# A change to a kernel

A Trainium2 kernel in Tile. Each change is traced through the code before it is run; then its result is given, and at the end why.

## The inputs

From the reference program:

~~~python
D_MODEL = 1024
BATCH = 1
SEQ = 512
DEPTH = 1
CHUNK = 64
CONV_CH = D_MODEL
CONV_WIDTH = 31
SG_WIDTH = D_MODEL
SG_HEADS = 8
SG_HEAD_DIM = SG_WIDTH // SG_HEADS
SG_BLOCK = 128
N_GROUPS = 4
EXPERTS_PER_GROUP = 8
N_EXPERTS = N_GROUPS * EXPERTS_PER_GROUP
TOP_K = 2
D_EXPERT = D_MODEL // 2
EXPERT_BLOCK = 256
IN_COLS = 2 * CONV_CH + 2 * SG_WIDTH + 2 * D_MODEL
EPS = 1e-6
kernel_name = "hybrid_conformer_gmlp_hmoe_block"
_drawn_inputs = setup_inputs
def setup_inputs(seed: int = 0) -> dict:
    key = jax.random.key(seed)
    ks = jax.random.split(key, 28)
    L, D = DEPTH, D_MODEL
    nrm = lambda k, shape, s: jax.random.normal(k, shape, jnp.float32) * s
    return {
        "x": nrm(ks[0], (BATCH, SEQ, D), 1.0),
        "norm_mix_g": 1.0 + nrm(ks[1], (L, D), 0.02),
        "w_in": nrm(ks[2], (L, D, IN_COLS), D ** -0.5),
        "b_in": nrm(ks[3], (L, IN_COLS), 0.02),
        "conv_w": nrm(ks[4], (L, CONV_WIDTH, CONV_CH), CONV_WIDTH ** -0.5),
        "conv_b": nrm(ks[5], (L, CONV_CH), 0.02),
        "conv_ln_g": 1.0 + nrm(ks[6], (L, CONV_CH), 0.02),
        "conv_ln_b": nrm(ks[7], (L, CONV_CH), 0.02),
        "w_conv_out": nrm(ks[8], (L, CONV_CH, D), CONV_CH ** -0.5),
        "b_conv_out": nrm(ks[9], (L, D), 0.02),
        "sg_ln_g": 1.0 + nrm(ks[10], (L, SG_WIDTH), 0.02),
        "sg_ln_b": nrm(ks[11], (L, SG_WIDTH), 0.02),
        "w_sg": nrm(ks[12], (L, SG_HEADS, SG_BLOCK, SG_BLOCK), SG_BLOCK ** -0.5),
        "b_sg": 1.0 + nrm(ks[13], (L, SG_HEADS, SG_BLOCK), 0.02),
        "w_sg_out": nrm(ks[14], (L, SG_WIDTH, D), SG_WIDTH ** -0.5),
        "b_sg_out": nrm(ks[15], (L, D), 0.02),
        "w_out": nrm(ks[16], (L, D, D), D ** -0.5),
        "b_out": nrm(ks[17], (L, D), 0.02),
        "norm_ffn_g": 1.0 + nrm(ks[18], (L, D), 0.02),
        "w_router_group": nrm(ks[19], (L, D, N_GROUPS), D ** -0.5),
        "b_router_group": nrm(ks[20], (L, N_GROUPS), 0.01),
        "w_router_expert": nrm(ks[21], (L, D, N_EXPERTS), D ** -0.5),
        "b_router_expert": nrm(ks[22], (L, N_EXPERTS), 0.01),
        "w_expert_gate": nrm(ks[23], (L, N_EXPERTS, D, D_EXPERT), D ** -0.5),
        "w_expert_up": nrm(ks[24], (L, N_EXPERTS, D, D_EXPERT), D ** -0.5),
        "w_expert_down": nrm(ks[25], (L, N_EXPERTS, D_EXPERT, D), D_EXPERT ** -0.5),
        "norm_final_g": 1.0 + nrm(ks[26], (D,), 0.02),
    }
def setup_inputs(seed=0):
    import zlib
    import numpy as np
    out = dict(_drawn_inputs(seed))
    spreads = {}
    factors = {'conv_ln_g': 17.69,
     'conv_ln_b': 19.413,
     'b_conv_out': 13.057,
     'sg_ln_g': 23.862,
     'sg_ln_b': 22.137,
     'b_sg': 21.276,
     'b_router_group': 34.952,
     'b_router_expert': 23.284,
     'norm_final_g': 7.834,
     'conv_b': 2.85,
     'b_sg_out': 8.0,
     'b_out': 7.282,
     'norm_ffn_g': 6.158}
    for name, (base, spread) in spreads.items():
        noise = np.random.default_rng([zlib.crc32(name.encode()), seed]).standard_normal(out[name].shape)
        drawn = base * np.exp(spread * noise) if base else spread * noise
        out[name] = __import__('jax').numpy.asarray(drawn.astype(out[name].dtype))
    for name, factor in factors.items():
        out[name] = (out[name] * factor).astype(out[name].dtype)
    return out
~~~

## The kernel

This version passes the check below. Parts that the changes do not touch are left out, as marked.

~~~python
from contextlib import ExitStack
import numpy as np
import concourse.bass as bass
import concourse.tile as tile
from concourse import mybir
F32 = mybir.dt.float32
FR = mybir.dt.float32r
I32 = mybir.dt.int32
F16 = mybir.dt.float16
AF = mybir.ActivationFunctionType
ALU = mybir.AluOpType
AX = mybir.AxisListType
PSUM = bass.MemoryType.PSUM
DRAM = bass.MemoryType.DRAM
T, D, NB, KT, H, CW = 512, 1024, 4, 8, 8, 31
NE, NG, EPG, DE = 32, 4, 8, 512
NCH = 36
NS, NBIG, DEEP = 2, 17, 2
ORDER = "sb" * 3 + "sbb" * 6 + "s" * 6
EPS = 1e-6
PAD = CW - 1
BIG = 1.0e30
(V_BA1, V_BA2, V_BU, V_BGB, V_BGA, V_BCO, V_BSO, V_CB, V_CG, V_CBB, V_SG, V_SB) = range(12)
R_GM, R_BV, R_GF, R_BO, R_GN, R_BS, R_BR = (0, 1024, 2048, 3072, 4096, 5120, 6144)
ROWS = 6144 + 36
def pack(x, norm_mix_g, w_in, b_in, conv_w, conv_b, conv_ln_g, conv_ln_b, w_conv_out, b_conv_out,
# ... lines 27 to 32 left out
    def proj(w):
        return w[0].reshape(KT, 128, 8, 128).transpose(2, 1, 0, 3)
    def chunk(t0, t1):
        return np.concatenate([t0, t1], axis=2).reshape(128, 2048)
# ... lines 37 to 49 left out
    cw = a["conv_w"][0].reshape(CW, 8, 128).transpose(2, 1, 0).reshape(128, 8 * CW)
    wr = np.concatenate([a["w_router_group"][0], a["w_router_expert"][0]], axis=1)
    wr = wr.reshape(KT, 128, 36).transpose(1, 0, 2).reshape(128, KT * 36)
    cst = np.concatenate([np.stack(vs).transpose(2, 0, 1).reshape(128, 96), cw, wr], axis=1)
    rows = np.concatenate([a["norm_mix_g"][0], bi[3].reshape(-1), a["norm_ffn_g"][0], a["b_out"][0],
                           a["norm_final_g"], a["b_sg"][0].reshape(-1), a["b_router_group"][0],
                           a["b_router_expert"][0]])[None]
    wsg = a["w_sg"][0].transpose(2, 0, 1).reshape(128, 1024)
    gu = np.stack([a["w_expert_gate"][0], a["w_expert_up"][0]], axis=1).reshape(NE, 2, 2, 4, 128, DE)
    gu = gu.transpose(0, 2, 4, 1, 3, 5).reshape(NE, 2, 128, 4096)
    dn = a["w_expert_down"][0].reshape(NE, 1, 4, 128, D).transpose(0, 1, 3, 2, 4).reshape(NE, 1, 128, 4096)
    wexp = np.concatenate([gu, dn], axis=1)
    return {"x": a["x"][0], "wmix": np.stack(ch), "cst": cst, "rows": rows, "wsg": wsg, "wexp": wexp}
def body(tc, nc, d, out, dbg=None):
    es = ExitStack()
    pe, act, dve, pool, sp = nc.tensor, nc.scalar, nc.vector, nc.gpsimd, nc.sync
    dbg = dbg or {}
    x, wmix, cst, rows, wsg, wexp = (d[k] for k in ("x", "wmix", "cst", "rows", "wsg", "wexp"))
    def mk(name, bufs=1, **k):
        return es.enter_context(tc.tile_pool(name=name, bufs=bufs, **k))
    keep = mk("keep")
    mp, mq = ExitStack(), ExitStack()
    big = mq.enter_context(tc.tile_pool(name="big", bufs=3))
    wsp = mq.enter_context(tc.tile_pool(name="wsp", bufs=3))
    stg = mq.enter_context(tc.tile_pool(name="stg", bufs=2))
    tmp = mp.enter_context(tc.tile_pool(name="tmp", bufs=2, side="right"))
    ddr = mk("ddr", space=DRAM)
    es.enter_context(tc.manual_schedule())
    h2d = ddr.tile([T, D], F32, name="h2d")
    yd = ddr.tile([2 * T, D], F32, name="yd")
    ident = keep.tile([128, 128], F32, name="ident")
    cs = keep.tile([128, 96 + 8 * CW + KT * 36], F32, name="cs")
    eps = keep.tile([128, 1], F32, name="eps")
    vec = lambda v, j: cs[:, v * 8 + j:v * 8 + j + 1]
    cw = lambda j, t: cs[:, 96 + j * CW + t:96 + j * CW + t + 1]
    wr = cs[:, 96 + 8 * CW:].rearrange("p (k c) -> p k c", k=KT)
    def rowb(c0, n):
        return bass.AP(tensor=rows.tensor, offset=rows.offset + c0, ap=[[0, 128], [1, n]])
    def rsqrt(dst, v, tmp, scale=1.0):
        act.activation(dst, v, AF.Sqrt, bias=eps, scale=scale)
        dve.tensor_scalar(tmp, v, scale, EPS, ALU.mult, ALU.add)
        dve.reciprocal(dst, dst)
        dve.scalar_tensor_tensor(tmp, dst, -0.5, tmp, ALU.mult, ALU.mult)
        dve.tensor_tensor(tmp, tmp, dst, ALU.mult)
        dve.scalar_tensor_tensor(dst, tmp, 1.5, dst, ALU.add, ALU.mult)
    ps = mk("ps", 6, space=PSUM)
    ps2 = mk("ps2", 2, space=PSUM)
    def acc():
        return ps.tile([128, 512], F32, name="acc", tag="acc")
    def aux():
        return ps2.tile([128, 512], F32, name="aux", tag="aux")
    F, HI, LO = {}, {}, {}
    def stage(i):
        if i < NCH:
            F[i] = stg.tile([128, 2048], F32, name=f"f{i}", tag="f")
            sp.dma_start(F[i], wmix[i])
    def split_into(i, src, np_, he=None):
        HI[i] = wsp.tile([128, 2048], FR, name=f"hi{i}", tag="hi")
        LO[i] = wsp.tile([128, 2048], FR, name=f"lo{i}", tag="lo")
        if he is None:
            act.activation(HI[i], src, AF.Copy)
        else:
            he.tensor_copy(HI[i], src)
        n = 2048 - np_
# ... lines 114 to 116 left out
        if np_:
            pool.tensor_tensor(LO[i][:, n:], src[:, n:], h[:, n:], ALU.subtract)
    def split(i, np_=1024, he=None):
        if i < NCH:
            split_into(i, F[i], np_, he)
    def w3(i):
        r = lambda t: t.rearrange("p (k c) -> p k c", k=KT)
        return r(HI[i]), r(LO[i])
    xs = big.tile([128, NB, D], F32, name="xs", tag="st")
    gr = tmp.tile([1, D], F32, name="gr", tag="wg", bufs=1)
# ... lines 127 to 135 left out
    vali = keep.tile([128, 8], F32, name="vali")
    slot = keep.tile([128, 128], F32, name="slot")
    i8 = keep.tile([128, 8], F32, name="i8")
    for t_, pat, base, mul in ((vali, [[128, 8]], 1, 1), (slot, [[1, 128]], 0, 0), (i8, [[1, 8]], 0, 0)):
        pool.iota(t_, pattern=pat, base=base, channel_multiplier=mul, allow_small_or_imprecise_dtypes=True)
    dve.tensor_scalar(ident, slot, 1.0, vali[:, 0:1], ALU.add, ALU.is_equal)
    desc = keep.tile([128, NE], F32, name="desc")
    pool.iota(desc, pattern=[[-1, NE]], base=NE, channel_multiplier=0, allow_small_or_imprecise_dtypes=True)
    dve.tensor_scalar(desc, desc, 1.0 / 64, None, ALU.mult)
    kre, kce, hf01 = (keep.tile([128, n], F32, name=q) for q, n in (("kre", NE), ("kce", 2), ("hf01", 1)))
# ... lines 146 to 151 left out
    ones = keep.tile([128, 128], F32, name="ones")
    pool.memset(ones, 1.0)
    gp = [aux(), aux()]
    for hf in range(2):
        pe.matmul(gp[hf], ones[:1], gr[:, hf * 512:hf * 512 + 512], start=True, stop=True)
    tri16 = keep.tile([128, 128], F16, name="tri16")
    ones16 = keep.tile([128, 128], F16, name="ones16")
    ecol = keep.tile([NE, 128], F16, name="ecol")
# ... lines 160 to 162 left out
    st = tmp.tile([128, 3 * NB + 1], F32, name="st1", tag="st1", bufs=1)
    act.activation(st[:, 3 * NB:], eps, AF.Sqrt)
    hT = big.tile([128, 2, KT, T], FR, name="hT", tag="st")
    cv = big.tile([128, 2, KT, T], F32, name="cv", tag="st")
    cA, cY = cv[:, 0], cv[:, 1]
    def evac_hl(hi, lo, p):
        act.activation(hi, p, AF.Copy)
        dve.tensor_tensor(lo, p, hi.bitcast(F32), ALU.subtract)
    def head_a(b):
        sq = tmp.tile([128, D], F32, name="sq", tag="bv", bufs=1)
        act.activation(sq, xs[:, b], AF.Square, accum_out=st[:, b:b + 1])
        rsqrt(st[:, NB + b:NB + b + 1], st[:, b:b + 1], st[:, 2 * NB + b:2 * NB + b + 1], 1.0 / D)
    def head_s(b):
        for hf in range(2):
            xx = xs[:, b, hf * 512:hf * 512 + 512]
            dve.scalar_tensor_tensor(xx, xx, st[:, NB + b:NB + b + 1], gp[hf], ALU.mult, ALU.mult)
    def head_b(b):
        for hf in range(2):
            p = acc()
            for k in range(4):
                kk = hf * 4 + k
                pe.transpose(p[:, k * 128:(k + 1) * 128], xs[:, b, kk * 128:(kk + 1) * 128], ident)
            pv = p.rearrange("p (k t) -> p k t", k=4)
            evac_hl(hT[:, 0, hf * 4:hf * 4 + 4, b * 128:(b + 1) * 128],
                    hT[:, 1, hf * 4:hf * 4 + 4, b * 128:(b + 1) * 128], pv)
# ... lines 188 to 191 left out
    head_s(1)
    split(0, 1024, pool)
    head_b(1)
    head_a(2)
# ... lines 196 to 199 left out
    SC = {}
    brb = keep.tile([128, 36], F32, name="brb")
    gfp = keep.tile([128, 8], F32, name="gfp")
    def spatial_load():
        sp.dma_start(brb, rowb(R_BR, 36))
        sp.dma_start(gfp, bass.AP(tensor=rows.tensor, offset=rows.offset + R_GF, ap=[[1, 128], [128, 8]]))
        dve.tensor_tensor(wr, wr, gfp.unsqueeze(2).to_broadcast([128, KT, 36]), ALU.mult)
        SC["wg"] = tmp.tile([128, H, 128], F32, name="wg", tag="wg", bufs=1)
        sp.dma_start(SC["wg"], wsg.rearrange("p (h q) -> p h q", h=H))
        pool.memset(SC["wg"][64:128, :, 0:64], 0.0)
        SC["bv"] = tmp.tile([128, D], F32, name="bv", tag="bv", bufs=1)
        sp.dma_start(SC["bv"], rowb(R_BV, D))
        SC["TT"] = tmp.tile([128, H, 128], F32, name="TT", tag="TT", bufs=1)
        sp.dma_start(SC["TT"], rowb(R_BS, D).rearrange("p (h q) -> p h q", h=H))
    def spatial():
        wg, TT = SC["wg"], SC["TT"]
        for hf in range(2):
            p = aux()
            pe.matmul(p, ones, wg[:, hf * 4:hf * 4 + 4], start=True, stop=True)
            for k in range(4):
                h = hf * 4 + k
                dve.scalar_tensor_tensor(TT[:, h], p[:, k * 128:(k + 1) * 128], vec(V_SB, h), TT[:, h],
                                         ALU.mult, ALU.add)
    bg, BI = [], [0]
    def run_bg(n):
        for _ in range(n):
            live = [q for q in bg if q]
            if not live:
                return
            i = BI[0] % min(len(live), 2)
            live[i].pop(0)()
            BI[0] += 1
    bgp = []
    def run_bgp(n):
        for _ in range(min(n, len(bgp))):
            bgp.pop(0)()
    def taps_pool(j):
        def tap(s_):
            def f():
                q = tmp.tile([128, T], F32, name="q", tag="sgt")
                t = PAD - s_
                if s_ == 0:
                    act.activation(cY[:, j], cA[:, j], AF.Identity, scale=cw(j, t), bias=vec(V_CB, j))
                else:
                    act.activation(q[:, s_:], cA[:, j, :T - s_], AF.Copy, scale=cw(j, t))
                    pool.tensor_tensor(cY[:, j, s_:], cY[:, j, s_:], q[:, s_:], ALU.add)
            return f
        for t in range(CW):
            bgp.append(tap(t))
    def taps(j):
        def tap(s_):
            def f():
                t = PAD - s_
                if s_ == 0:
                    dve.tensor_scalar(cY[:, j], cA[:, j], cw(j, t), vec(V_CB, j), ALU.mult, ALU.add)
                else:
                    dve.scalar_tensor_tensor(cY[:, j, s_:], cA[:, j, :T - s_], cw(j, t), cY[:, j, s_:],
                                             ALU.mult, ALU.add)
            return f
        bg.append([tap(t) for t in range(CW)])
    def mm_feat(p, hi, lo, mv):
        n = 0
        for k in range(KT):
            for w, m in ((hi, 0), (hi, 1), (lo, 0)):
                pe.matmul(p, w[:, k], mv[:, m, k], start=n == 0, stop=n == 3 * KT - 1)
                n += 1
    def mm_tok(p, hi, lo, mv, b):
        n = 0
        bs = slice(b * 128, (b + 1) * 128)
        for k in range(KT):
            for w, m in ((hi, 0), (lo, 0), (hi, 1)):
                pe.matmul(p[:, :256], mv[:, m, k, bs], w[:, k], start=n == 0, stop=n == 3 * KT - 1)
                n += 1
    def pre(i):
        split(i + 2, 1024 if i < 1 else 2048)
        stage(i + 4)
    def unit_a(i):
        j = i
        hi, lo = w3(i)
        p1, p2 = acc(), acc()
        if i == 0:
            def part(b, n, w, m):
                bs = slice(b * 256, (b + 1) * 256)
                for p, c in ((p1, 0), (p2, 128)):
                    for k in range(KT):
                        pe.matmul(p[:, bs], w[:, k, c:c + 128], hT[:, m, k, bs], start=n + k == 0,
                                  stop=n == 2 and k == KT - 1)
            for b in range(2):
                part(b, 0, hi, 0)
# ... lines 289 to 294 left out
            pre(i)
        else:
            pre(i)
            mm_feat(p1, hi[:, :, :128], lo[:, :, :128], hT)
            mm_feat(p2, hi[:, :, 128:], lo[:, :, 128:], hT)
        run_bg(14)
        run_bgp(5)
        sg = tmp.tile([128, T], F32, name="sg", tag="sg")
        act.activation(sg, p2, AF.Sigmoid, bias=vec(V_BA2, j))
        dve.scalar_tensor_tensor(cA[:, j], p1, vec(V_BA1, j), sg, ALU.add, ALU.mult)
        taps(j) if j > 1 else taps_pool(j)
        if i == 0:
            stage(3)
        if i == 1:
            spatial_load()
        if i == 6:
            spatial()
    V = keep.tile([128, NB, D], F32, name="V", tag="X")
    vst = tmp.tile([128, NB, 2, 6], F32, name="vst", tag="vst", bufs=1)
    vmv = tmp.tile([128, NB, 2], F32, name="vmv", tag="vmv", bufs=1)
    vrs = tmp.tile([128, 2, NB], F32, name="vrs", tag="vrs", bufs=1)
    def unit_v(i):
        c = i - 8
        hi, lo = w3(i)
        pre(i)
        for b in range(NB):
            p = acc()
            mm_tok(p, hi, lo, hT, b)
            run_bg(2)
            run_bgp(1)
            vv = V[:, b, c * 256:(c + 1) * 256]
            dve.tensor_tensor(vv, p[:, :256], SC["bv"][:, c * 256:(c + 1) * 256], ALU.add)
            act.activation(vv, vv, AF.Gelu)
            if c % 2:
                dve.bn_stats(vst[:, b, c // 2], V[:, b, (c // 2) * 512:(c // 2) * 512 + 512])
        if c == 3:
            for b in range(NB):
                dve.bn_aggr(vmv[:, b], vst[:, b])
            rsqrt(vrs[:, 0], vmv[:, :, 1], vrs[:, 1])
            for b in range(NB):
                dve.tensor_scalar(V[:, b], V[:, b], vmv[:, b, 0:1], vrs[:, 0, b:b + 1], ALU.subtract, ALU.mult)
    def evac_s(hl, j, s):
        act.activation(hl[:, 0, j], s, AF.Copy)
        dve.tensor_tensor(hl[:, 1, j], s, hl[:, 0, j].bitcast(F32), ALU.subtract)
    S = {}
    UU = {}
    def unit_u(i):
        hi, lo = w3(i)
        pre(i)
        if i == 12:
            S["s"] = big.tile([128, 2, KT, T], FR, name="sT", tag="st")
        for q in range(2):
# ... lines 347 to 351 left out
            u = tmp.tile([128, T], F32, name="u", tag="sg")
# ... lines 353 to 356 left out
    def unit_s(i):
        for q in range(2):
# ... lines 359 to 363 left out
            s1 = tmp.tile([128, NB, 128], F32, name="s1", tag="s1")
# ... lines 365 to 370 left out
    SG = {}
    def unit_g(i, vb):
        hi, lo = w3(i)
        pre(i)
        for q in range(2):
            j = ((i - 16) % 8 // 2) * 2 + q
            p = acc()
            mm_feat(p, hi[:, :, q * 128:q * 128 + 128], lo[:, :, q * 128:q * 128 + 128], hT)
            if i == 16 and q == 0:
                unit_s(15)
            run_bg(8)
            SG[j] = tmp.tile([128, T], F32, name="sgt", tag="sgt")
            act.activation(SG[j], p, AF.Sigmoid, bias=vec(vb, j))
    def unit_yb(i):
# ... lines 385 to 388 left out
        if i == 17:
            S["mB"] = keep.tile([128, KT, T], F32, name="mB", tag="X")
# ... lines 391 to 396 left out
    def unit_ya(i):
        hi, lo = w3(i)
        pre(i)
        if i == 25:
            S["m"] = big.tile([128, 2, KT, T], FR, name="mT", tag="st")
        for q in range(2):
# ... lines 403 to 405 left out
            m = tmp.tile([128, T], F32, name="m", tag="s1")
# ... lines 407 to 409 left out
    def colsum(src):
        p = aux()
        for k in range(KT):
            g = 32 * (k % 4)
            pe.matmul(p[g:g + 32], ones[:, :32], src[:, k], start=k < 4, stop=k >= 4, skip_group_check=True)
        q = tmp.tile([128, T], F32, name="cs", tag="s1")
        act.activation(q, p, AF.Copy, scale=1.0 / 32)
        return q
    def colsum2(q):
        p = aux()
        pe.matmul(p, ones, q, start=True, stop=True)
        return p
    def conv_ln_mean():
        run_bg(1000)
        run_bgp(100)
        S["q"] = colsum(cY)
    def conv_ln_d():
        p = colsum2(S["q"])
        for k in range(KT):
            dve.scalar_tensor_tensor(cY[:, k], p, -1.0 / D, cY[:, k], ALU.mult, ALU.add)
            act.activation(cA[:, k], cY[:, k], AF.Square)
    def conv_ln_var():
        S["q"] = colsum(cA)
    def conv_ln_z():
        p = colsum2(S["q"])
        r = tmp.tile([128, 2, T], F32, name="crs", tag="bv", bufs=1)
        rsqrt(r[:, 0], p, r[:, 1], 1.0 / D)
        for k in range(KT):
            dve.tensor_tensor(cY[:, k], cY[:, k], r[:, 0], ALU.mult)
            act.activation(cY[:, k], cY[:, k], AF.Silu, bias=vec(V_CBB, k), scale=vec(V_CG, k))
    def conv_ln_out():
        S["y"] = big.tile([128, 2, KT, T], FR, name="yT", tag="st")
        for k in range(KT):
            evac_s(S["y"], k, cY[:, k])
# ... lines 444 to 460 left out
    def dump(name, t):
        if name in dbg:
            sp.dma_start(dbg[name], t)
    mp.close()
    m1 = es.enter_context(tc.tile_pool(name="m1", bufs=1, side="right", reuse_waits="tile"))
    X2 = keep.tile([128, NB, D], F32, name="X2", tag="X")
    rbo = m1.tile([128, D], F32, name="rbo", tag="rbo")
# ... lines 468 to 474 left out
    scr = m1.tile([128, D], F32, name="scr", tag="rbo")
    cused = [0]
    def kt_(shape, name, dt=F32):
        n = int(np.prod(shape)) * (1 if dt == F16 else 2)
        c = cused[0]
        if c + n > 2 * (96 + 8 * CW):
            return keep.tile([128] + shape, dt, name=name)
        cused[0] += n
        v = cs[:, c // 2:(c + n) // 2]
        v = v if dt == F32 else v.bitcast(dt)
        names = "abcd"[:len(shape)]
        return v.rearrange(f"p ({' '.join(names)}) -> p {' '.join(names)}", **dict(zip(names, shape)))
    def bc(t, n):
        return t.unsqueeze(len(t.shape)).to_broadcast(list(t.shape) + [n])
    ss, sr, LG = kt_([NB, 4], "ss"), kt_([3, NB], "sr"), kt_([NB, 36], "LG")
    gmx, V8, rk = kt_([NB], "gmx"), kt_([NB, 8], "V8"), kt_([8], "rk")
    A = kt_([2, NB, NE], "A", F16)
# ... lines 492 to 497 left out
    def out_mm(c, b):
        hi, lo = w3(32 + c)
        p = acc()
        mm_tok(p, hi, lo, S["m"], b)
        xx = X2[:, b, c * 256:(c + 1) * 256]
        dve.tensor_tensor(xx, p[:, :256], xx, ALU.add)
        act.activation(p[:, 256:], xx, AF.Square, accum_out=ss[:, b, c:c + 1])
    xTs = {}
    def out_tr(c, b):
        p = aux()
        for k in range(2):
            pe.transpose(p[:, k * 128:(k + 1) * 128], X2[:, b, (2 * c + k) * 128:(2 * c + k + 1) * 128], ident)
        xTs[c, b] = xT = m1.tile([128, 256], F32, name="x2T", tag=("xh", "xl")[(b + c) % 2])
        act.activation(xT, p[:, :256], AF.Copy)
    def out_logits(c, b):
        xT = xTs[c, b]
        for k in range(2):
            pe.matmul(lgp[:, b * 36:b * 36 + 36], xT[:, k * 128:(k + 1) * 128], wr[:, 2 * c + k],
                      start=(c, b, k) == (0, 0, 0), stop=c == 3 and k == 1, skip_group_check=True)
    def scratch(b):
        o = 512 * (b % 2)
        t = [scr[:, o + q * NE:o + q * NE + NE] for q in range(4)]
        ov = scr[:, o + 128:o + 128 + NE].bitcast(F16).rearrange("p (j e) -> p j e", j=2)
        oh = scr[:, o + 256:o + 384].bitcast(F16).rearrange("p (j e) -> p j e", j=2)
        return t, ov, oh
    def route_norm(b):
        bs = slice(b, b + 1)
        dve.tensor_reduce(sr[:, 0, bs], ss[:, b], AX.X, ALU.add)
        rsqrt(sr[:, 1, bs], sr[:, 0, bs], sr[:, 2, bs], 1.0 / D)
    def route_sel(b):
        bs = slice(b, b + 1)
        t, ov, oh = scratch(b)
# ... lines 530 to 551 left out
    def route_rank(b):
        t, ov, oh = scratch(b)
        p = acc()
        pe.matmul(p[:, :NE], tri16, S16[:, b], start=True, stop=False)
        pe.matmul(p[:, :NE], ones16, P16[:, b], start=False, stop=True)
        for j in range(2):
            r = rk[:, j * NB + b:j * NB + b + 1]
            dve.scalar_tensor_tensor(t[3], A[:, j, b], 1.0, p[:, :NE], ALU.mult, ALU.mult, accum_out=r)
        for j in range(2):
            r = rk[:, j * NB + b:j * NB + b + 1]
            dve.tensor_scalar(oh[:, j], slot, r, None, ALU.is_equal)
    def route_tab(b):
        t, ov, oh = scratch(b)
        for j in range(2):
            pe.matmul(tab[:, :NS], oh[:, j], ov[:, j, :NS], start=b + j == 0, stop=b + j == NB, skip_group_check=True)
            pe.matmul(tabT, ov[:, j], oh[:, j], start=False, stop=b + j == NB, skip_group_check=True)
    def h2_out(b):
        h2[b] = m1.tile([128, D], F32, name=f"h2{b}", tag="ysb", bufs=2)
        act.activation(h2[b], X2[:, b], AF.Copy, scale=sr[:, 1, b:b + 1])
        pool.dma_start(h2d[b * 128:(b + 1) * 128], h2[b])
    steps = [(0, b) for b in range(NB)] + [(c, b) for b in range(NB) for c in (1, 2, 3)]
    pre(32)
    for n, (c, b) in enumerate(steps):
        out_mm(c, b)
        if c == 0 and b == NB - 1:
            split(35, 2048)
        for lag, f in ((1, out_tr), (2, out_logits)):
            if n >= lag:
                f(*steps[n - lag])
        for lag, f in ((1, route_norm), (2, h2_out), (2, route_sel), (4, route_rank), (5, route_tab)):
            if n >= lag and steps[n - lag][0] == 3:
                f(steps[n - lag][1])
    mq.close()
    m2 = es.enter_context(tc.tile_pool(name="m2", bufs=1, reuse_waits="tile"))
    cap = [128] * NS + [min(128, 2 * T // (r - NS + 1)) for r in range(NS, NE)]
    order, bs_, ss_ = list(range(NS)), list(range(NS, NBIG)), list(range(NBIG, NE))
    for c in ORDER:
        order.append((bs_ if c == "b" else ss_).pop(0))
    loads = [(0, 0), (0, 1), (1, 0), (1, 1), (0, 2), (1, 2), (2, 0), (2, 1)]
    for n in range(3, NE):
        loads += [(n, 0), (n, 1), (n - 1, 2)]
    loads.append((NE - 1, 2))
    SLOTS = (0, 1, 4, 5, 8, 6, 7, 2, 3)
    NSLOT = len(SLOTS)
    W, EV, nld = {}, {}, [0]
    def wtile(k):
        return m2.tile([128, 4096], F32, name=f"w{k}", tag=f"w{SLOTS[k % NSLOT]}")
    W0 = {k: wtile(k) for k in sorted(range(NSLOT), key=lambda k: SLOTS[k]) if SLOTS[k] < 8}
    XG = [m2.tile([128, D], F32, name=f"xg{q}", tag=f"xg{q}") for q in range(2)]
    pads = [m2.tile([128, DE], F32, name=f"pad{q}", tag=q) for q in ("sg", "h")]
    for q in ("hh", "hl"):
        m2.tile([128, DE], F32, name=f"room{q}", tag=q)
    W0.update({k: wtile(k) for k in range(NSLOT) if SLOTS[k] == 8})
    inflight = []
    after = mybir.DependencyInfo(mybir.DependencyClass.Sync, mybir.DependencyReason.DATA)
    def throttle(ins):
        inflight.append(ins)
        if len(inflight) > DEEP:
            tc.add_manual_dep(ins.ins, inflight[-1 - DEEP].ins.name, after, reason="loads in turn")
    def piece():
        k = nld[0]
        if k >= len(loads):
            return
        nld[0] += 1
        n, q = loads[k]
        W[n, q] = W0.pop(k) if k in W0 else wtile(k)
        r = order[n]
        if r < NS:
            throttle(sp.dma_start(W[n, q], wexp[r, q]))
            return
        if r not in EV:
            EV[r] = nc.values_load(eid[0:1, r:r + 1], engines=(mybir.EngineType.SP,), min_val=0, max_val=NE - 1,
                                   skip_runtime_bounds_check_because="an expert's number")
        throttle(sp.dma_start(W[n, q], wexp[bass.ds(EV[r], 1), q].rearrange("o p c -> p (o c)")))
    for _ in range(6):
        piece()
    out_tr(*steps[-1])
    out_logits(*steps[-2])
    route_norm(NB - 1)
    out_logits(*steps[-1])
    h2_out(NB - 1)
    route_rank(NB - 2)
    route_tab(NB - 2)
    for q in range(2):
        pool.memset(XG[q], 0.0)
    route_sel(NB - 1)
    route_rank(NB - 1)
    route_tab(NB - 1)
    fill = [0, 0]
    def sm(shape):
        n = int(np.prod(shape))
        q = 0 if fill[0] + n <= DE else 1
        v = pads[q][:, fill[q]:fill[q] + n]
        fill[q] += n
        if len(shape) > 1:
            names = "abcd"[:len(shape)]
            v = v.rearrange(f"p ({' '.join(names)}) -> p {' '.join(names)}", **dict(zip(names, shape)))
        return v
    def slots(p, n, gi_, si_):
        tb = sm([3, n])
        dve.tensor_scalar(tb[:, 0], p, 0.0, 8192.0, ALU.is_equal, ALU.mult)
        dve.scalar_tensor_tensor(tb[:, 1], p, -1.0, tb[:, 0], ALU.add, ALU.add)
        dve.tensor_scalar(tb[:, 2], tb[:, 1], float(T), -float(T), ALU.is_ge, ALU.mult)
        dve.tensor_tensor(gi_, tb[:, 1], tb[:, 2], ALU.add)
        if si_ is not None:
            dve.tensor_copy(si_, tb[:, 1])
        return tb[:, 1]
    gi, si = kt_([NE], "gi", I32), kt_([NE], "si", I32)
    eid = kt_([NE], "eid", I32)
    def gather(n):
        if n >= NE:
            return
        r = order[n]
        m = cap[r]
        pool.indirect_dma_start(out=XG[n % len(XG)][:m], out_offset=None, in_=h2d,
                                in_offset=bass.IndirectOffsetOnAxis(ap=gi[:m, r:r + 1], axis=0),
                                bounds_check=T - 1, oob_is_err=False)
    slots(tab[:, :NS], NS, gi[:, :NS], si[:, :NS])
    gather(0)
    gather(1)
    pc = acc()
    pe.matmul(pc[:, :NE], ones16, P16[:, NB - 1], start=True, stop=False)
    pe.matmul(pc[:, :NE], ones16, S16[:, NB - 1], start=False, stop=True)
    pe.matmul(pc[:NE, 64:65], P16[:, NB - 1], ones16[:, :1], start=False, stop=False, skip_group_check=True)
    pe.matmul(pc[:NE, 64:65], S16[:, NB - 1], ones16[:, :1], start=False, stop=True, skip_group_check=True)
    krow, kcol, kr = sm([NE]), sm([1]), sm([1])
    dve.tensor_tensor(krow, pc[:, :NE], kre, ALU.add)
    dve.tensor_tensor(kcol[:NE], pc[:NE, 64:65], kce[:NE, 0:1], ALU.add)
    kg = sm([NE])
    dve.scalar_tensor_tensor(kg[:NE], krow[:NE], kcol[:NE], ones[:NE, :NE], ALU.is_gt, ALU.mult, accum_out=kr[:NE])
    Pm = sm([NE // 2]).bitcast(F16)[:NE]
    dve.tensor_scalar(Pm, slot[:NE, :NE], kr[:NE], None, ALU.is_equal)
    pq = acc()
    pe.matmul(pq[:, :NE], ecol, Pm, start=True, stop=True)
    dve.tensor_scalar(eid, pq[:, :NE], -1.0, None, ALU.add)
    tT = sm([2, 64]).rearrange("p a b -> p (a b)").bitcast(F16).rearrange("p (q s) -> p q s", q=2)[:NE]
    act.activation(tT[:, 0], tabT, AF.Copy)
    for q in range(2):
        dve.tensor_copy(tT[:, 1, q * 64:q * 64 + 64], tabT[:, :64])
    pt = acc()
    pe.matmul(pt[:, :NBIG], tT[:, 0], Pm[:, :NBIG], start=True, stop=True)
    pe.matmul(pt[:, NBIG:NE], tT[:, 1], Pm[:, NBIG:], start=True, stop=True)
    tb1 = slots(pt[:, NS:NE], NE - NS, gi[:, NS:], None)
    dve.tensor_copy(si[:, NS:NBIG], tb1[:, :NBIG - NS])
    dve.tensor_scalar(si[:, NBIG:], tb1[:, NBIG - NS:], 2.0, hf01, ALU.mult, ALU.add)
    mx, over = kt_([1], "mx"), kt_([1], "over", I32)
    dve.tensor_reduce(mx, pc[:, :NE], AX.X, ALU.max)
    dve.tensor_scalar(over, mx, 128.0, None, ALU.is_gt)
    XG += [m1.tile([128, D], F32, name=f"xg{2 + q}", tag=t) for q, t in enumerate(("gfb", "rbo"))]
    for q in (2, 3):
        pool.memset(XG[q], 0.0)
        gather(q)
    E, XT = {}, {}
    def x_tr(n):
        if n >= NE:
            return
        m = 128 if order[n] < NBIG else 64
        xg = XG[n % len(XG)]
        XT[n] = xT = m1.tile([128, KT, m], F32, name="xT", tag=("xh", "xl")[n % 2])
        nb = m * KT // 512
        kb = KT // nb
        for hf in range(nb):
            p = aux()
            for k in range(kb):
                kk = hf * kb + k
                pe.transpose(p[:, k * m:(k + 1) * m], xg[:m, kk * 128:(kk + 1) * 128], ident[:m, :m])
            pv = p.rearrange("p (k t) -> p k t", k=kb)
            ks = slice(hf * kb, hf * kb + kb)
            dve.tensor_tensor(xT[:, ks], pv, bc(gfp[:, ks], m), ALU.mult)
        gather(n + len(XG))
    def up(n, c):
        small = order[n] >= NBIG
        if c == 0:
            E[n] = {}
            p = acc()
            E[n]["g"], E[n]["u"] = (p[64:128], p[:64]) if small else (p, acc())
        w = W[n, c].rearrange("p (q k f) -> p q k f", q=2, k=4)
        for kk in range(4):
            kt = c * 4 + kk
            for q in range(2):
                pe.matmul(E[n]["gu"[q]], XT[n][:, kt], w[:, q, kk], start=kt == 0, stop=kt == KT - 1,
                          skip_group_check=True)
    def glu(n):
        m = 128 if order[n] < NBIG else 64
        s_ = m2.tile([128, DE], F32, name="sg", tag="sg")[:m]
        act.activation(s_, E[n]["g"], AF.Silu)
        E[n]["h"] = h = m2.tile([128, DE], F32, name="h", tag="h")[:m]
        dve.tensor_tensor(h, s_, E[n]["u"], ALU.mult)
    def h_tr(n):
        m = 128 if order[n] < NBIG else 64
        p = acc()
        for k in range(4):
            pe.transpose(p[:, k * m:(k + 1) * m], E[n]["h"][:, k * 128:(k + 1) * 128], ident[:m, :m])
        hh = m2.tile([128, 4, m], F32, name="hh", tag="hh")
        act.activation(hh, p[:, :4 * m].rearrange("p (k t) -> p k t", k=4), AF.Copy)
        E[n]["hT"] = hh
    ydh = yd.rearrange("t (h c) -> (t h) c", h=2)
    def down(n):
        small = order[n] >= NBIG
        p = acc()
        y = [p[:64], p[64:]] if small else [p, acc()]
        w = W[n, 2].rearrange("p (k f) -> p k f", k=4)
        for kt in range(4):
            for hf in range(2):
                pe.matmul(y[hf], E[n]["hT"][:, kt], w[:, kt, hf * 512:hf * 512 + 512], start=kt == 0, stop=kt == 3,
                          skip_group_check=True)
        ysb = m1.tile([128, 512 if small else D], F32, name="ysb", tag="ysb", bufs=2)
        if small:
            dve.tensor_copy(ysb, p)
        else:
            act.activation(ysb[:, :512], y[0], AF.Copy)
            dve.tensor_copy(ysb[:, 512:], y[1])
        r = order[n]
        m = 128 if small else cap[r]
        pool.indirect_dma_start(out=ydh if small else yd,
                                out_offset=bass.IndirectOffsetOnAxis(ap=si[:m, r:r + 1], axis=0),
                                in_=ysb[:m], in_offset=None, bounds_check=(4 if small else 2) * T - 1, oob_is_err=False)
    for _ in range(NSLOT - 6):
        piece()
    x_tr(0)
    for n in range(NE):
        for c in range(2):
            up(n, c)
            piece()
        glu(n)
        x_tr(n + 1)
        if n:
            down(n - 1)
            piece()
        h_tr(n)
    down(NE - 1)
    def overflow():
        fill[:] = [0, 0]
        pads[:] = [m2.tile([128, DE], F32, name=f"opad{q}", tag=q) for q in ("sg", "h")]
        pn = acc()
        for b in range(NB):
            pe.matmul(pn[:NE, :128], S16[:, b], ones16, start=b == 0, stop=b == NB - 1)
        n16 = m2.tile([128, 2, 128], F16, name="n16", tag="hl")
        nv = n16[:NE, 0]
        dve.tensor_scalar(nv, pn[:NE, :128], 128.0, None, ALU.is_gt)
        for c in (256.0, 384.0):
            dve.scalar_tensor_tensor(nv, pn[:NE, :128], c, nv, ALU.is_gt, ALU.add)
        pb = acc()
        pe.matmul(pb[:, :NE + 1], nv, tri16[:NE, :NE + 1], start=True, stop=True)
        base = sm([NE + 1])
        dve.tensor_copy(base, pb[:, :NE + 1])
        rb, rm, ob, t8 = sm([8]), sm([8]), sm([8]), sm([8])
        dve.tensor_scalar(rb, rk, 128.0, None, ALU.is_ge)
        for c in (256.0, 384.0):
            dve.scalar_tensor_tensor(rb, rk, c, rb, ALU.is_ge, ALU.add)
        dve.scalar_tensor_tensor(rm, rb, -128.0, rk, ALU.mult, ALU.add)
        Aq = A.rearrange("p j b e -> p (j b) e")
        pa = sm([8, NE])
        dve.tensor_tensor(pa, Aq, base[:, :NE].unsqueeze(1).to_broadcast([128, 8, NE]), ALU.mult)
        dve.tensor_reduce(ob, pa, AX.X, ALU.add)
        dve.scalar_tensor_tensor(ob, rb, -1.0, ob, ALU.add, ALU.add)
        dve.tensor_scalar(t8, rb, 0.0, -1000.0, ALU.is_equal, ALU.mult)
        dve.tensor_tensor(ob, ob, t8, ALU.add)
        oh2 = m2.tile([128, 8, 128], F16, name="oh2", tag="hh")
        dve.tensor_tensor(oh2, slot.unsqueeze(1).to_broadcast([128, 8, 128]), bc(rm, 128), ALU.is_equal)
        ov2 = n16[:, 1, :64].rearrange("p (q i) -> p q i", q=8)
        o2 = sm([8, 8])
        dve.tensor_tensor(o2, i8.unsqueeze(1).to_broadcast([128, 8, 8]), bc(ob, 8), ALU.is_equal)
        dve.tensor_tensor(ov2, o2, bc(vali, 8), ALU.mult)
        p2 = acc()
        for q in range(8):
            pe.matmul(p2[:, :8], oh2[:, q], ov2[:, q], start=q == 0, stop=q == 7)
        gi2, si2 = kt_([8], "gi2", I32), kt_([8], "si2", I32)
# ... lines 820 to 830 left out
        NR = NE * 384
        def wload(t, q, i):
            pool.indirect_dma_start(out=t, out_offset=None, in_=wrows,
                                    in_offset=bass.IndirectOffsetOnAxis(ap=wi[:, q, i:i + 1], axis=0),
                                    bounds_check=NR - 1, oob_is_err=False)
        for i in range(7):
            wp = [m2.tile([128, 4096], F32, name=f"wo{q}", tag=f"w{3 * (i % 3) + q}") for q in range(3)]
# ... lines 838 to 840 left out
            pool.indirect_dma_start(out=xg, out_offset=None, in_=h2d,
                                    in_offset=bass.IndirectOffsetOnAxis(ap=gi2[:, i:i + 1], axis=0),
                                    bounds_check=T - 1, oob_is_err=False)
            xT = m1.tile([128, KT, 128], F32, name="xTo", tag="xh")
            for hf in range(2):
                p = aux()
                for k in range(4):
                    kk = hf * 4 + k
                    pe.transpose(p[:, k * 128:(k + 1) * 128], xg[:, kk * 128:(kk + 1) * 128], ident)
                ks = slice(hf * 4, hf * 4 + 4)
                dve.tensor_tensor(xT[:, ks], p.rearrange("p (k t) -> p k t", k=4), bc(gfp[:, ks], 128), ALU.mult)
            pg = [acc(), acc()]
            for q in range(2):
                for k in range(KT):
                    wv = wp[k // 4].rearrange("p (q k f) -> p q k f", q=2, k=4)
                    pe.matmul(pg[q], xT[:, k], wv[:, q, k % 4], start=k == 0, stop=k == KT - 1)
            h = m2.tile([128, DE], F32, name="ho", tag="h")
            act.activation(h, pg[0], AF.Silu)
            dve.tensor_tensor(h, h, pg[1], ALU.mult)
            p = acc()
            for k in range(4):
                pe.transpose(p[:, k * 128:(k + 1) * 128], h[:, k * 128:(k + 1) * 128], ident)
            hT_ = m2.tile([128, 4, 128], F32, name="hTo", tag="hh")
            dve.tensor_copy(hT_.rearrange("p k t -> p (k t)"), p)
            ysb = m1.tile([128, D], F32, name="yso", tag="ysb", bufs=2)
            wv = wp[2].rearrange("p (k f) -> p k f", k=4)
            for hf in range(2):
                y = acc()
                for k in range(4):
                    pe.matmul(y, hT_[:, k], wv[:, k, hf * 512:hf * 512 + 512], start=k == 0, stop=k == 3)
                act.activation(ysb[:, hf * 512:hf * 512 + 512], y, AF.Copy)
            pool.indirect_dma_start(out=yd, out_offset=bass.IndirectOffsetOnAxis(ap=si2[:, i:i + 1], axis=0),
                                    in_=ysb, in_offset=None, bounds_check=2 * T - 1, oob_is_err=False)
    rv = nc.values_load(over[0:1, 0:1], min_val=0, max_val=1, skip_runtime_bounds_check_because="a flag")
    with tc.If(rv > 0):
        overflow()
    wt = kt_([4, NB], "wt")
    ge, gs = kt_([NB, NG], "ge"), kt_([NB], "gs")
    dve.tensor_tensor(ge, LG[:, :, :NG], bc(gmx, NG), ALU.subtract)
    act.activation(ge, ge, AF.Exp)
    dve.tensor_reduce(gs, ge, AX.X, ALU.add)
    dve.reciprocal(gs, gs)
    dve.tensor_tensor(wt[:, 0], V8[:, :, 1], V8[:, :, 0], ALU.subtract)
    act.activation(wt[:, 0], wt[:, 0], AF.Exp)
    dve.tensor_scalar(wt[:, 1], wt[:, 0], 1.0, None, ALU.add)
    dve.reciprocal(wt[:, 1], wt[:, 1])
    dve.tensor_tensor(wt[:, 2], wt[:, 1], gs, ALU.mult)
    dve.tensor_tensor(wt[:, 3], wt[:, 2], wt[:, 0], ALU.mult)
    gnb = m2.tile([128, D], F32, name="gnb", tag="w2")
    sp.dma_start(gnb, rowb(R_GN, D))
    Y = [m2.tile([128, NB, D], F32, name=f"Y{j}", tag=f"w{j}") for j in range(2)]
    for b in range(NB):
        for j in range(2):
            sp.dma_start(Y[j][:, b], yd[j * T + b * 128:j * T + (b + 1) * 128])
    fs = kt_([3, NB], "fs")
    for b in range(NB):
        for j in range(2):
            dve.scalar_tensor_tensor(X2[:, b], Y[j][:, b], wt[:, 2 + j, b:b + 1], X2[:, b], ALU.mult, ALU.add)
        act.activation(Y[0][:, b], X2[:, b], AF.Square, accum_out=fs[:, 0, b:b + 1])
        rsqrt(fs[:, 1, b:b + 1], fs[:, 0, b:b + 1], fs[:, 2, b:b + 1], 1.0 / D)
        dve.scalar_tensor_tensor(X2[:, b], X2[:, b], fs[:, 1, b:b + 1], gnb, ALU.mult, ALU.mult)
        act.dma_start(out[b * 128:(b + 1) * 128], X2[:, b])
    es.close()
def build(tc, nc, d, o, **k):
    body(tc, nc, d, o["out"], dbg=o)
def kernel(**inputs):
    import concourse.bacc as bacc
    from concourse.bass_utils import run_bass_kernel_spmd
    arrays = {k: np.ascontiguousarray(v) for k, v in pack(**inputs).items()}
    nc = bacc.Bacc("TRN2", target_bir_lowering=False, num_devices=1)
    d = {k: nc.dram_tensor(f"in_{k}", v.shape, mybir.dt.from_np(v.dtype), kind="ExternalInput").ap()
         for k, v in arrays.items()}
    out = nc.dram_tensor("out", [T, D], F32, kind="ExternalOutput").ap()
    with tile.TileContext(nc) as tc:
        body(tc, nc, d, out)
    r = run_bass_kernel_spmd(nc, [{f"in_{k}": v for k, v in arrays.items()}], core_ids=[0])
    return r.results[0]["out"].reshape(1, T, D)
~~~

## The check

Each version is built for the chip and then run in the instruction-level simulator with its race detector on. The run must end, and the outputs must be finite and agree with the reference within bounds. A version can fail by a data race, a semaphore race, a deadlock, NaN or inf, wrong values, a read of memory that it has not written, or a refusal by the build. The simulator fills memory that was never written with NaN and refuses most reads of bytes that still belong to an earlier tile. Tile gives a tile its slot at its first write; tiles of one tag take their slots in the order in which the code first writes them, while other ready work may be reordered; a deadlock over slots is found when the kernel is built. The race detector takes semaphore waits and drains, with what follows from them, as order. Queue order serves between TensorE's matmuls and transposes, except in the row-tile case below; on another engine it does not order a compute instruction's write after an earlier compute instruction's read, whatever the distance. It also counts as data races, when nothing orders them, two engines on one PSUM bank and 32-partition quadrant, reads included; two matmuls from different row tiles of one tiling mode into one bank and quadrant; and two Pool instructions in which different Q7 cores both read or both write the same 16 partitions, the cores being counted from each operand's start partition. A wait on an engine's compute instruction covers its earlier compute instructions. Most reads of SBUF or PSUM bytes last written under another tensor's name are refused, padding included.

## Change 1, to the kernel above

~~~diff
--- before.py
+++ after.py
@@ -77,6 +77,7 @@
     es.enter_context(tc.manual_schedule())
     h2d = ddr.tile([T, D], F32, name="h2d")
     yd = ddr.tile([2 * T, D], F32, name="yd")
+    yo = ddr.tile([2 * T, D], F32, name="yo")
     ident = keep.tile([128, 128], F32, name="ident")
     cs = keep.tile([128, 96 + 8 * CW + KT * 36], F32, name="cs")
     eps = keep.tile([128, 1], F32, name="eps")
@@ -220,6 +221,8 @@
                 h = hf * 4 + k
                 dve.scalar_tensor_tensor(TT[:, h], p[:, k * 128:(k + 1) * 128], vec(V_SB, h), TT[:, h],
                                          ALU.mult, ALU.add)
+    def zero_rows(t, z):
+        sp.dma_start(t.rearrange("(p r) (h c) -> p (r h) c", p=128, h=2), z.unsqueeze(1).to_broadcast([128, 16, DE]))
     bg, BI = [], [0]
     def run_bg(n):
         for _ in range(n):
@@ -307,6 +310,10 @@
             stage(3)
         if i == 1:
             spatial_load()
+        if i == 3:
+            z = tmp.tile([128, DE], F32, name="z", tag="s1")
+            pool.memset(z, 0.0)
+            zero_rows(yd, z)
         if i == 6:
             spatial()
     V = keep.tile([128, NB, D], F32, name="V", tag="X")
@@ -590,7 +597,7 @@
     loads = [(0, 0), (0, 1), (1, 0), (1, 1), (0, 2), (1, 2), (2, 0), (2, 1)]
     for n in range(3, NE):
         loads += [(n, 0), (n, 1), (n - 1, 2)]
-    loads.append((NE - 1, 2))
+    loads = loads[:-6] + [("late", 0)] + loads[-6:] + [("Y", 0), ("Y", 1), (NE - 1, 2)]
     SLOTS = (0, 1, 4, 5, 8, 6, 7, 2, 3)
     NSLOT = len(SLOTS)
     W, EV, nld = {}, {}, [0]
@@ -602,7 +609,7 @@
     for q in ("hh", "hl"):
         m2.tile([128, DE], F32, name=f"room{q}", tag=q)
     W0.update({k: wtile(k) for k in range(NSLOT) if SLOTS[k] == 8})
-    inflight = []
+    inflight, scattered = [], []
     after = mybir.DependencyInfo(mybir.DependencyClass.Sync, mybir.DependencyReason.DATA)
     def throttle(ins):
         inflight.append(ins)
@@ -610,11 +617,18 @@
             tc.add_manual_dep(ins.ins, inflight[-1 - DEEP].ins.name, after, reason="loads in turn")
     def piece():
         k = nld[0]
-        if k >= len(loads):
+        if k >= len(loads) or (loads[k][0] == "Y" and not scattered):
             return
         nld[0] += 1
         n, q = loads[k]
         W[n, q] = W0.pop(k) if k in W0 else wtile(k)
+        if n == "late":
+            late()
+            return
+        if n == "Y":
+            Y = W[n, q].rearrange("p (b c) -> p b c", b=NB)
+            sp.dma_start(Y, yd[q * T:q * T + T].rearrange("(b p) c -> p b c", p=128))
+            return
         r = order[n]
         if r < NS:
             throttle(sp.dma_start(W[n, q], wexp[r, q]))
@@ -622,7 +636,10 @@
         if r not in EV:
             EV[r] = nc.values_load(eid[0:1, r:r + 1], engines=(mybir.EngineType.SP,), min_val=0, max_val=NE - 1,
                                    skip_runtime_bounds_check_because="an expert's number")
-        throttle(sp.dma_start(W[n, q], wexp[bass.ds(EV[r], 1), q].rearrange("o p c -> p (o c)")))
+        parts = 2 if (n, q) == (NE - 1, 2) else 1
+        for z in range(parts):
+            zs = slice(z * 4096 // parts, (z + 1) * 4096 // parts)
+            throttle(sp.dma_start(W[n, q][:, zs], wexp[bass.ds(EV[r], 1), q, :, zs].rearrange("o p c -> p (o c)")))
     for _ in range(6):
         piece()
     out_tr(*steps[-1])
@@ -694,6 +711,10 @@
     tb1 = slots(pt[:, NS:NE], NE - NS, gi[:, NS:], None)
     dve.tensor_copy(si[:, NS:NBIG], tb1[:, :NBIG - NS])
     dve.tensor_scalar(si[:, NBIG:], tb1[:, NBIG - NS:], 2.0, hf01, ALU.mult, ALU.add)
+    sv = kt_([2, 2], "sv")
+    for q in range(2):
+        dve.tensor_scalar(sv[:, q, 0:1], tb1[:, order[NE - 2 + q] - NS:order[NE - 2 + q] - NS + 1], 1.0, None, ALU.mult)
+        dve.tensor_scalar(sv[:, q, 1:2], sv[:, q, 0:1], -float(T), None, ALU.add)
     mx, over = kt_([1], "mx"), kt_([1], "over", I32)
     dve.tensor_reduce(mx, pc[:, :NE], AX.X, ALU.max)
     dve.tensor_scalar(over, mx, 128.0, None, ALU.is_gt)
@@ -761,11 +782,64 @@
         else:
             act.activation(ysb[:, :512], y[0], AF.Copy)
             dve.tensor_copy(ysb[:, 512:], y[1])
+        if n >= NE - 2:
+            E[n]["y"] = ysb
+            return
         r = order[n]
         m = 128 if small else cap[r]
         pool.indirect_dma_start(out=ydh if small else yd,
                                 out_offset=bass.IndirectOffsetOnAxis(ap=si[:m, r:r + 1], axis=0),
                                 in_=ysb[:m], in_offset=None, bounds_check=(4 if small else 2) * T - 1, oob_is_err=False)
+    wt = kt_([4, NB], "wt")
+    ge, gs = kt_([NB, NG], "ge"), kt_([NB], "gs")
+    dve.tensor_tensor(ge, LG[:, :, :NG], bc(gmx, NG), ALU.subtract)
+    act.activation(ge, ge, AF.Exp)
+    dve.tensor_reduce(gs, ge, AX.X, ALU.add)
+    dve.reciprocal(gs, gs)
+    dve.tensor_tensor(wt[:, 0], V8[:, :, 1], V8[:, :, 0], ALU.subtract)
+    act.activation(wt[:, 0], wt[:, 0], AF.Exp)
+    dve.tensor_scalar(wt[:, 1], wt[:, 0], 1.0, None, ALU.add)
+    dve.reciprocal(wt[:, 1], wt[:, 1])
+    dve.tensor_tensor(wt[:, 2], wt[:, 1], gs, ALU.mult)
+    dve.tensor_tensor(wt[:, 3], wt[:, 2], wt[:, 0], ALU.mult)
+    fs = kt_([3, NB], "fs")
+    LT = {}
+    def late():
+        t = W["late", 0]
+        LT["gnb"] = t[:, :D]
+        sp.dma_start(LT["gnb"], rowb(R_GN, D))
+        LT["oh"] = t[:, D:2 * D].rearrange("p (q t) -> p q t", q=2)
+        LT["wr"] = t[:, 2 * D:3 * D].rearrange("p (j t) -> p j t", j=2)
+        LT["io"], LT["tm"] = t[:, 3 * D:3 * D + T], t[:, 3 * D + T:]
+        pool.iota(LT["io"], pattern=[[1, T]], base=0, channel_multiplier=0, allow_small_or_imprecise_dtypes=True)
+    def late_rows(j):
+        p = aux()
+        for b in range(NB):
+            dg = LT["tm"][:, b * 128:b * 128 + 128]
+            dve.tensor_scalar(dg, ident, wt[:, 2 + j, b:b + 1], None, ALU.mult)
+            pe.matmul(p[:, b * 128:b * 128 + 128], ones, dg, start=True, stop=True)
+        act.activation(LT["wr"][:, j], p, AF.Copy)
+    def late_oh(q):
+        oh = LT["oh"][:, q]
+        dve.scalar_tensor_tensor(oh, LT["io"], sv[:, q, 0:1], LT["wr"][:, 0], ALU.is_equal, ALU.mult)
+        dve.scalar_tensor_tensor(LT["tm"], LT["io"], sv[:, q, 1:2], LT["wr"][:, 1], ALU.is_equal, ALU.mult)
+        dve.tensor_tensor(oh, oh, LT["tm"], ALU.add)
+    def late_add(n, b):
+        oh = LT["oh"][:, n - NE + 2]
+        for hf in range(2):
+            p, h = acc(), slice(hf * 64, hf * 64 + 64)
+            pe.matmul(p, oh[h, b * 128:b * 128 + 128], E[n]["y"][h], start=True, stop=True)
+            xx = X2[:, b, hf * 512:hf * 512 + 512]
+            dve.tensor_tensor(xx, xx, p, ALU.add)
+    def y_add(Y, b):
+        for j in range(2):
+            yv = Y[j].rearrange("p (b c) -> p b c", b=NB)[:, b]
+            dve.scalar_tensor_tensor(X2[:, b], yv, wt[:, 2 + j, b:b + 1], X2[:, b], ALU.mult, ALU.add)
+    def finish(O, b):
+        act.activation(O[:, b], X2[:, b], AF.Square, accum_out=fs[:, 0, b:b + 1])
+        rsqrt(fs[:, 1, b:b + 1], fs[:, 0, b:b + 1], fs[:, 2, b:b + 1], 1.0 / D)
+        dve.scalar_tensor_tensor(O[:, b], X2[:, b], fs[:, 1, b:b + 1], LT["gnb"], ALU.mult, ALU.mult)
+        sp.dma_start(out[b * 128:(b + 1) * 128], O[:, b])
     for _ in range(NSLOT - 6):
         piece()
     x_tr(0)
@@ -777,10 +851,31 @@
         x_tr(n + 1)
         if n:
             down(n - 1)
+            if n == NE - 2:
+                scattered.append(True)
+                piece()
+                piece()
             piece()
         h_tr(n)
+        if n in (NE - 4, NE - 3):
+            late_rows(n - NE + 4)
+        if n == NE - 2:
+            late_oh(0)
+            late_oh(1)
+    Y = [W["Y", j] for j in range(2)]
+    for b in range(NB):
+        y_add(Y, b)
+    for b in range(NB):
+        late_add(NE - 2, b)
     down(NE - 1)
+    O = wtile(nld[0] + 1).rearrange("p (b c) -> p b c", b=NB)
+    for b in range(NB):
+        late_add(NE - 1, b)
+        finish(O, b)
     def overflow():
+        z = m2.tile([128, DE], F32, name="z", tag="w0")
+        pool.memset(z, 0.0)
+        zero_rows(yo, z)
         fill[:] = [0, 0]
         pads[:] = [m2.tile([128, DE], F32, name=f"opad{q}", tag=q) for q in ("sg", "h")]
         pn = acc()
@@ -869,37 +964,21 @@
                 for k in range(4):
                     pe.matmul(y, hT_[:, k], wv[:, k, hf * 512:hf * 512 + 512], start=k == 0, stop=k == 3)
                 act.activation(ysb[:, hf * 512:hf * 512 + 512], y, AF.Copy)
-            pool.indirect_dma_start(out=yd, out_offset=bass.IndirectOffsetOnAxis(ap=si2[:, i:i + 1], axis=0),
+            pool.indirect_dma_start(out=yo, out_offset=bass.IndirectOffsetOnAxis(ap=si2[:, i:i + 1], axis=0),
                                     in_=ysb, in_offset=None, bounds_check=2 * T - 1, oob_is_err=False)
+        Yo = [m2.tile([128, 4096], F32, name=f"yo{j}", tag=f"w{j}") for j in range(2)]
+        Oo = m2.tile([128, 4096], F32, name="oo", tag="w2").rearrange("p (b c) -> p b c", b=NB)
+        gno = m2.tile([128, D], F32, name="gno", tag="w3")
+        LT["gnb"] = gno
+        sp.dma_start(gno, rowb(R_GN, D))
+        for j in range(2):
+            sp.dma_start(Yo[j].rearrange("p (b c) -> p b c", b=NB), yo[j * T:j * T + T].rearrange("(b p) c -> p b c", p=128))
+        for b in range(NB):
+            y_add(Yo, b)
+            finish(Oo, b)
     rv = nc.values_load(over[0:1, 0:1], min_val=0, max_val=1, skip_runtime_bounds_check_because="a flag")
     with tc.If(rv > 0):
         overflow()
-    wt = kt_([4, NB], "wt")
-    ge, gs = kt_([NB, NG], "ge"), kt_([NB], "gs")
-    dve.tensor_tensor(ge, LG[:, :, :NG], bc(gmx, NG), ALU.subtract)
-    act.activation(ge, ge, AF.Exp)
-    dve.tensor_reduce(gs, ge, AX.X, ALU.add)
-    dve.reciprocal(gs, gs)
-    dve.tensor_tensor(wt[:, 0], V8[:, :, 1], V8[:, :, 0], ALU.subtract)
-    act.activation(wt[:, 0], wt[:, 0], AF.Exp)
-    dve.tensor_scalar(wt[:, 1], wt[:, 0], 1.0, None, ALU.add)
-    dve.reciprocal(wt[:, 1], wt[:, 1])
-    dve.tensor_tensor(wt[:, 2], wt[:, 1], gs, ALU.mult)
-    dve.tensor_tensor(wt[:, 3], wt[:, 2], wt[:, 0], ALU.mult)
-    gnb = m2.tile([128, D], F32, name="gnb", tag="w2")
-    sp.dma_start(gnb, rowb(R_GN, D))
-    Y = [m2.tile([128, NB, D], F32, name=f"Y{j}", tag=f"w{j}") for j in range(2)]
-    for b in range(NB):
-        for j in range(2):
-            sp.dma_start(Y[j][:, b], yd[j * T + b * 128:j * T + (b + 1) * 128])
-    fs = kt_([3, NB], "fs")
-    for b in range(NB):
-        for j in range(2):
-            dve.scalar_tensor_tensor(X2[:, b], Y[j][:, b], wt[:, 2 + j, b:b + 1], X2[:, b], ALU.mult, ALU.add)
-        act.activation(Y[0][:, b], X2[:, b], AF.Square, accum_out=fs[:, 0, b:b + 1])
-        rsqrt(fs[:, 1, b:b + 1], fs[:, 0, b:b + 1], fs[:, 2, b:b + 1], 1.0 / D)
-        dve.scalar_tensor_tensor(X2[:, b], X2[:, b], fs[:, 1, b:b + 1], gnb, ALU.mult, ALU.mult)
-        act.dma_start(out[b * 128:(b + 1) * 128], X2[:, b])
     es.close()
 def build(tc, nc, d, o, **k):
     body(tc, nc, d, o["out"], dbg=o)
~~~

### Trace

1. The diff in order:
   - DRAM tile `yo`, [1024, 1024] F32.
   - `zero_rows`, an SP DMA from a broadcast [128, 512] tile.
   - In `unit_a`, i == 3: `z` on tmp tag `s1`, a Pool memset, and `yd` zeroed.
   - `loads` gains `("late", 0)`, `("Y", 0)` and `("Y", 1)`, with `(NE - 1, 2)` last.
   - `piece` gains a guard on `scattered`, branches for late and Y, and a last load in two halves.
   - `sv` [2, 2] through `kt_`, taken from `tb1`.
   - `down` keeps `ysb` for the last two experts and does not scatter it.
   - `wt`, `ge`, `gs` and `fs` move ahead of the expert loop.
   - `late`, `late_rows`, `late_oh`, `late_add`, `y_add` and `finish` are new. They use `w` slot tiles, PSUM `aux` and `acc`, and X2.
   - Loop calls at n = 28, 29 and 30, then the tail with `O = wtile(nld[0] + 1)`.
   - `overflow` scatters to `yo` and redoes the output. The old tail is removed.

2. `zero_rows`: does the view fit? With p=128, r=8 and h=2, row stride 1024 and half stride 512 merge into 16 runs of 512. The source is [128, 16, 512] with a zero step on the read side only, so each destination element is named once. `z` is 2 KiB, as is `s1` [128, 4, 128]. The memset writes all of `z` before the DMA reads it. The view is legal.

3. Does any row of `yd` reach the Y load unwritten? The zeroing covers all 1024 rows, and the rows of the last two experts stay zero there. The scatters follow it in the code on the same DRAM tile, so Tile records the write-after-write. Those rows are finite zeros.

4. `sv`: does it name the right slots? `ORDER` has 3+6+6 = 15 s and 3+12 = 15 b, and its last six are s, so order[30] = 30 and order[31] = 31, both at least NBIG = 17. `tT[:, 1]` repeats `tabT[:, :64]` in both halves, so partitions 64..127 carry the same token slots as 0..63. `tb1` holds the token for choice 0 and token + 512 for choice 1. `sv[..., 1]` subtracts T. An empty slot gives 8191, or 7679 after the subtraction, which matches no iota value in 0..511. The selection is right.

5. `late_add`: are the operands legal? `oh[h, ...]` is [64, 128] and `E[n]["y"][h]` is [64, 512], both starting at partition 0 or 64. The small `ysb` holds columns 0..511 in partitions 0..63 and the rest in 64..127, so each `hf` reads its own half. The two row tiles write separate `acc()` tiles, hence different banks. VectorE reads one PSUM operand. This closes.

6. Index arithmetic of `loads`. Eight entries come first, then n = 3..31 adds 3·29 = 87, giving 95 entries (0..94). For n ≥ 3, (n,0) is at 3n−1, (n,1) at 3n and (n−1,2) at 3n+1. The cut `loads[:-6]` keeps 0..88. So late is 89; (30,0), (30,1), (29,2), (31,0), (31,1) and (30,2) are 90..95; Y0 is 96, Y1 is 97 and (31,2) is 98.

7. Calls of `piece`: 6 and then 3 before the loop give k = 0..8. Iteration 0 takes 9 and 10. Iteration n then starts at k = 3n+8.
   - First trip, n = 1: k = 11, 12, 13; their slots last held k−9 = 2, 3, 4, which are (1,0), (1,1), (0,2). Each has just been used.
   - Middle trip, n = 15: k = 53, 54, 55 follow 44, 45, 46 = (15,0), (15,1), (14,2), all used.
   - n = 27: k = 89 is late, following 80 = (27,0), used. k = 90 and 91 follow (27,1) and (26,2).
   - n = 28: k = 92, 93, 94 follow 83, 84, 85 = (28,0), (28,1), (27,2).
   - n = 29: k = 95 follows 86 = (29,0). The next call meets Y with `scattered` empty and returns, as does the third.
   - n = 30: the calls at c = 0 and 1 return. After `down(29)`, `scattered` is set and three calls take 96, 97 and 98.

8. Do 96 and 97 find free slots? Tile 96 uses SLOTS[6] = 7, last held by 87 = (29,1), used in iteration 29. Tile 97 uses SLOTS[7] = 2, last held by 88 = (28,2), read by `down(28)` in iteration 29. Both earlier tiles have all their readers in the code by then. The Y loads also come after `down(29)`, the last scatter to `yd`.

9. Does 98 find a free slot? 98 mod 9 = 8, so SLOTS[8] = 3. The previous tile on `w3` is k = 89, and 89 mod 9 = 8 as well. Its `m2` pool has bufs=1, so (31,2) needs the very bytes of the late tile.

10. Is the late tile finished at that point? `LT["gnb"]`, `LT["oh"]`, `LT["wr"]`, `LT["io"]` and `LT["tm"]` are all views of it. After the third call at n = 30 the code still runs `late_oh(0)` and `late_oh(1)`, which write `oh` and `tm`. `late_add(NE - 2, b)` then reads `oh`, `late_add(NE - 1, b)` reads it again, and `finish` reads `gnb`. None of these is behind the first write of tile 98.

11. Follow the waits. The DMA into `W[31, 2]` takes slot `w3` at its first write and must wait for the late tile's release, which depends on all its accessors. The last of them include `late_add(NE - 1, b)`, whose `E[31]["y"]` comes from `down(31)`. `down(31)` multiplies by `w = W[n, 2]` with n = 31, the tile whose DMA is waiting. The cycle is DMA(31,2), down(31), late_add(31), release of late, DMA(31,2). The two halves from `parts = 2` write the same tile and do not change it. `manual_schedule` keeps the code order on each engine, and `late_add(31)` could not move ahead in any case.

12. The remaining places. `O` is wtile(100), SLOTS[1] = 1, last held by 91 = (30,1), which is finished. `wt`, `ge` and `gs` read LG, gmx and V8, written by the routing; part of `route_sel` is left out. `late_rows` overwrites `tm` slices between matmuls, and Tile tracks that. In `overflow`, `w0` follows tile 90 = (30,0) and `yo` is zeroed before its scatter; some of its lines are left out. No earlier refusal shows among the new operands.

13. Weighing: the slot cycle of steps 9 to 11 does not depend on data or timing, and the builder's slot allocation would meet it before any simulation. The other places close. The forecast is a deadlock over tag `w3`, found while the kernel is built.

Verdict before the run: it deadlocks (chance of passing: 3 in 100).

### Result

The version deadlocked.

~~~text
DeadlockException: Deadlock detected!
Tile w98_5935 (needed by I-5936, InstDMACopy from kernel.py::642) is waiting for a slot of tag 'w3' of pool 'm2' (bufs=1); all of that tag's slots are held by w89_5694.
If the tiles on a line above must be live at the same time, raise bufs= for their tag or give some of them another tag.
  line 993, in kernel: with tile.TileContext(nc) as tc:
~~~

## Trying a fix

Steps 9 to 11 found it: w98 is (31, 2), and w89 is the late tile holding the only slot of `w3`. A repair must let load 98 follow a finished tile; moving late to index 90 does this, while O at index 100 skips late's `w0`.

~~~diff
--- before.py
+++ after.py
@@ -598,5 +598,5 @@
     for n in range(3, NE):
         loads += [(n, 0), (n, 1), (n - 1, 2)]
-    loads = loads[:-6] + [("late", 0)] + loads[-6:] + [("Y", 0), ("Y", 1), (NE - 1, 2)]
+    loads = loads[:-5] + [("late", 0)] + loads[-5:] + [("Y", 0), ("Y", 1), (NE - 1, 2)]
     SLOTS = (0, 1, 4, 5, 8, 6, 7, 2, 3)
     NSLOT = len(SLOTS)
~~~

Load 98 now follows 89 = (30, 0) on `w3`, whose readers in `up(30, 0)` precede it. Late at 90 follows 81 = (27, 1) on `w0`, just used, and is still written before `late_rows(0)` at n = 28. O takes `w1` after (30, 1). Slot and tile counts stay the same. The risk left is a second fault, such as a race or the overflow path, never yet simulated; the printed operands show none. Chance of passing: 88 in 100.

The patched version passed the check.

The pass confirms that the order of `loads` was the fault and that no second fault showed for the check; the patched version was not run on a chip. The patch cures the fault and gives up no part of the change: only `("late", 0)` and `(30, 0)` trade places. `z` in `overflow` now follows the late tile on `w0`, after its readers. Whether the check's inputs enter `overflow` is not shown.

## Why change 1 failed

The rule that decides the case is that a tag with one buffer must be released before its next tile's first write, so no access of the held tile, read or write, may depend on that write. It comes from the `bufs=1` of pool `m2` and from the message. Before the change, every tile in the rotation was a weight tile whose readers did not depend on the load nine places later.

On a chip. The build stops while the instructions are being ordered, so no program exists and nothing reaches a chip.

The trace in hindsight. The forecast was right, by the reported cause, and steps 9 to 11 decided it. The counts in steps 6 to 8 hold on recounting. The last sentence of step 10, as written, has the order the wrong way round: the accesses that it lists all come after the first write of tile 98 in the code, which is why the late tile is still held there. Step 11's remark that `manual_schedule` keeps the code order is an assumption about the builder, but its second ground, the data dependence of `late_add(31)`, is enough. Step 12 rested partly on left-out lines of `route_sel` and `overflow`. The patched version has the same `zero_rows`, `sv`, two-half load and `late_add` operands, so its pass settles those for the check.

To carry over. When a long-lived tile is inserted into a rotating list of slots, compute its index modulo the slot count and check that no access of the long-lived tile, read or write, needs a later tile on the same tag.
